# A change to a kernel

A Trainium2 kernel in Tile. Each change is traced through the code before it is run; then its result is given, and at the end why.

## The inputs

From the reference program:

~~~python
D_MODEL = 1024
BATCH = 1
SEQ = 512
DEPTH = 1
LN_EPS = 1e-5
RMS_EPS = 1e-6
GLA_HEADS = 4
GLA_DK = D_MODEL // 2
GLA_DV = D_MODEL
GLA_HK = GLA_DK // GLA_HEADS
GLA_HV = GLA_DV // GLA_HEADS
GLA_GATE_RANK = 16
GLA_TAU = 16.0
GLA_CHUNK = 64
MLA_HEADS = 8
MLA_Q_RANK = 384
MLA_KV_RANK = 256
MLA_NOPE = 128
MLA_ROPE = 64
MLA_V = 128
MLA_QK = MLA_NOPE + MLA_ROPE
ROPE_THETA = 10000.0
Q_BLOCK = 128
D_FF = 4 * D_MODEL
N_BRANCH = 2
DEEPNORM_ALPHA = (2.0 * DEPTH) ** 0.25
DEEPNORM_BETA = (8.0 * DEPTH) ** -0.25
IN_SPLITS = (GLA_DK, GLA_DK, GLA_DV, GLA_DV, GLA_GATE_RANK, MLA_Q_RANK, MLA_KV_RANK + MLA_ROPE, N_BRANCH * D_MODEL)
D_IN = sum(IN_SPLITS)
kernel_name = 'hybrid_gla_mla_deepnorm_block'
~~~

The reference program's inputs, by name, type and shape:

~~~text
x: float32 [1, 512, 1024]
positions: int32 [1, 512]
ln_in_g: float32 [1024]
ln_in_b: float32 [1024]
w_in: float32 [1, 1024, 5840]
w_gla_a2: float32 [1, 16, 512]
b_gla_a2: float32 [1, 512]
gla_norm_g: float32 [1, 1024]
w_o_gla: float32 [1, 1024, 1024]
q_a_norm_g: float32 [1, 384]
w_q_b: float32 [1, 384, 1536]
kv_a_norm_g: float32 [1, 256]
w_kv_b: float32 [1, 256, 2048]
w_o_mla: float32 [1, 1024, 1024]
b_gate: float32 [1, 2048]
w_out: float32 [1, 1024, 1024]
ln1_g: float32 [1, 1024]
ln1_b: float32 [1, 1024]
w_ff1: float32 [1, 1024, 4096]
w_ff2: float32 [1, 4096, 1024]
ln2_g: float32 [1, 1024]
ln2_b: float32 [1, 1024]
~~~

## The kernel

This version passes the check below. Parts that the changes do not touch are left out, as marked.

~~~python
import math
from contextlib import ExitStack
import numpy as np
import concourse.bass as bass
import concourse.tile as tile
from concourse import mybir
from concourse._compat import with_exitstack
F32 = mybir.dt.float32
F32R = mybir.dt.float32r
BF = mybir.dt.bfloat16
I32 = mybir.dt.int32
U8 = mybir.dt.uint8
AF = mybir.ActivationFunctionType
ALU = mybir.AluOpType
AX = mybir.AxisListType
P = 128
T = 512
D = 1024
NT = T // P
NK = D // P
LN_EPS = 1e-5
RMS_EPS = 1e-6
GH = 4
HV = 256
MH = 8
QR = 384
KVR = 256
NOPE = 128
ROPE = 64
HQ = NOPE + ROPE
DFF = 4 * D
ALPHA = 2.0 ** 0.25
C_Q, C_K, C_V, C_R, C_A, C_G = 0, 512, 1024, 2048, 3072, 3792
LAT = 720
LQ = 16
LKV = 400
LKR = 656
MAGIC = 12582912.0
# ... lines 39 to 41 left out
PI_F = float(np.nextafter(np.float32(math.pi), np.float32(0.0)))
LEVELS = (1, 2, 4, 8, 16, 32, 64)
PACK_A = P + 2 * NK
PACK_B = 3 + 2 + NK + GH + 2 * NK + 2 * NK + P + 32
@with_exitstack
def tile_hybrid_block(ctx: ExitStack, tc: tile.TileContext, I, out, dbg=None):
    nc = tc.nc
    dbg = dbg or {}
    consts = ctx.enter_context(tc.tile_pool(name="consts", bufs=1))
    pa = ctx.enter_context(tc.tile_pool(name="pa", bufs=32))
    pb = ctx.enter_context(tc.tile_pool(name="pb", bufs=22))
    sm = ctx.enter_context(tc.tile_pool(name="sm", bufs=4))
    pm = ctx.enter_context(tc.tile_pool(name="pm", bufs=4, space=bass.MemoryType.PSUM))
    px = ctx.enter_context(tc.tile_pool(name="px", bufs=4, space=bass.MemoryType.PSUM))
    uid = [0]
    def nm(s):
        uid[0] += 1
        return f"{s}_{uid[0]}"
    TAG_C = ('h0', 'qn', 'PT1', 'res', 'bc', 'T1', 'T2')
    TAG_W = {'wraw': 3, 'whi': 2, 'wlo': 2}
    def A(shape, dt=F32, n="a"):
        tag, bufs = ("C", 8) if n in TAG_C else (n, TAG_W[n]) if n in TAG_W else ("A", 24)
        return pa.tile(shape, dt, tag=tag, bufs=bufs, name=nm(n))
    def B(shape, dt=F32, n="b"):
        return pb.tile(shape, dt, tag="B", name=nm(n))
    def S(shape, dt=F32, n="s"):
        return sm.tile(shape, dt, tag=n, name=nm(n))
    def MM(n="mm"):
        return pm.tile([P, T], F32, tag="mm", name=nm(n))
    def PX(shape=(P, T), dt=F32, n="px"):
        return px.tile(list(shape), dt, tag="px", name=nm(n))
    def f(ap):
        return ap.bitcast(F32)
    act = nc.scalar.activation
    vtt = nc.vector.tensor_tensor
    vts = nc.vector.tensor_scalar
    stt = nc.vector.scalar_tensor_tensor
    gtt = nc.gpsimd.tensor_tensor
    mm = nc.tensor.matmul
    def bcast_row(name):
        t = A([P, D], F32, "bc")
        src = I[name]
        nc.scalar.dma_start(t, bass.AP(tensor=src.tensor, offset=src.offset, ap=[[0, P], [1, D]]))
        return t
    def split(src, hi, lo, scale=None):
        if scale is None:
            act(hi, src, AF.Copy)
            return vtt(lo, src, f(hi), op=ALU.subtract)
        else:
            act(hi, src, AF.Copy, scale=scale)
            return stt(lo, src, scale, f(hi), op0=ALU.mult, op1=ALU.subtract)
    ca = consts.tile([P, PACK_A], F32, name="ca")
    nc.scalar.dma_start(ca, I["c_pack_a"])
    xt = []
    def load_x(*tts):
        for tt in tts:
            t = A([P, D], F32, "x")
            for c in (slice(0, T), slice(T, D)) if tt == 0 else (slice(0, D),):
                nc.sync.dma_start(t[:, c], I["x"][tt * P:(tt + 1) * P, c])
            xt.append(t)
    load_x(0, 1)
    ident = ca[:, 0:P]
    g_in = ca[:, P:P + NK]
    b_in = ca[:, P + NK:P + 2 * NK]
    mhalf = consts.tile([P, 8], F32, name="mhalf")
    nc.vector.memset(mhalf, -0.5)
    identr = consts.tile([P, P], F32R, name="identr")
    identb = consts.tile([P, P], BF, name="identb")
    negb = consts.tile([P, P], BF, name="negb")
    stream = []
    st = {"dma": 0, "spl": 0, "gates": ()}
    DMA_AHEAD, SPLIT_AHEAD = 2, 1
    def plan(name, c0, n, k_lo=0, k_hi=None, heads=None, res=False, per=2):
        w = I[name]
        K = w.shape[0] // P
        k_hi = K if k_hi is None else k_hi
        idx = []
        for k0 in range(k_lo, k_hi, per):
            nk = min(per, k_hi - k0)
            if heads is None:
                src = w.rearrange("(k p) n -> p k n", p=P)
                dmas = [(slice(0, nk), src[:, k0:k0 + nk, c0:c0 + n], None)]
            else:
                hw, h0, nh = heads
                src = w.rearrange("(k p) (h c) -> p k h c", p=P, c=hw)
                cw = n // nh
                dmas = [(kk, src[:, k0 + kk, h0:h0 + nh, c0:c0 + cw], cw) for kk in range(nk)]
            idx.append(len(stream))
            stream.append({"dmas": dmas, "nk": nk, "n": n, "res": res})
        return {"idx": idx, "nk": k_hi - k_lo, "per": per}
    def pump(i):
        while st["dma"] < min(len(stream), i + 1 + DMA_AHEAD):
            e = stream[st["dma"]]
            st["dma"] += 1
            if "src" in e:
                continue
            raw = A([P, e["nk"], T * 2 // e["nk"]], F32, "wraw")
            for sl, src, cw in e["dmas"]:
                dst = raw[:, sl, :e["n"]]
                if cw is not None:
                    dst = dst.rearrange("p (h c) -> p h c", c=cw)
                nc.sync.dma_start(dst, src)
            e["raw"] = raw
        while st["spl"] < min(len(stream), i + 2 + SPLIT_AHEAD):
            e = stream[st["spl"]]
            if st["spl"] > i + e.get("ahead", SPLIT_AHEAD) and not e["res"]:
                break
            nk, n = e["nk"], e["n"]
            hi, lo = [A([P, nk, T * 2 // nk], F32R, w) for w in HOME["a" if e["res"] else e.get("home", "w")]]
            raw = e["src"]() if "src" in e else e.pop("raw")
            with ExitStack() as gates:
                for g in st["gates"]:
                    gates.enter_context(tc.issue_after(g.ins))
                st["ins"] = act(hi[:, :nk, :n], raw[:, :nk, :n], AF.Copy)
                vtt(lo[:, :nk, :n], raw[:, :nk, :n], f(hi[:, :nk, :n]), op=ALU.subtract)
            st["gates"] = ()
            e["w"] = (hi, lo)
            st["spl"] += 1
    def weights(pl, k):
        per = pl["per"]
        i = pl["idx"][k // per]
        pump(i)
        hi, lo = stream[i]["w"]
        return hi[:, k % per, :], lo[:, k % per, :]
    active = []
    def spawn(g):
        active.append(g)
        return g
    def step(g):
        try:
            next(g)
        except StopIteration:
            active.remove(g)
    WID = [2]
    def tick(width):
        for g in list(active[:width or WID[0]]):
            step(g)
    def finish(*gs):
        while any(g in active for g in gs):
            for g in list(active):
                if g in gs:
                    step(g)
    def part(x, i, c):
        return x[i][:, c] if isinstance(x, tuple) else x[:, i, c]
    def gemm_fm(pl, xs, n, evac, width=None, toks=slice(0, T), accs=None, guard=None):
        na = n // P
        accs = accs or [MM() for _ in range(na)]
        for k in range(pl["nk"]):
            hi, lo = weights(pl, k)
            xh, xl = part(xs[k], 0, toks), part(xs[k], 1, toks)
            first, last = k == 0, k == pl["nk"] - 1
            for a in range(na):
                c = slice(a * P, (a + 1) * P)
                o = accs[a][:, toks]
                mm(o, hi[:, c], xh, start=first, stop=False)
                mm(o, hi[:, c], xl, start=False, stop=False)
                mm(o, lo[:, c], xh, start=False, stop=last)
            if not last:
                tick(width)
        if guard:
            guard()
        if evac is not None:
            for a in range(na):
                evac(a, accs[a])
                if a == na // 2 - 1:
                    pump(pl["idx"][-1] + 1)
        tick(width)
        return accs
    def gemm_tm(pls, xs, n, evac, width=None, tts=range(NT), guard=None, ks=None, accs=None, new=None, fine=False):
        accs = {} if accs is None else accs
        share = n <= 256 and len(pls) == 1 and len(tts) == NT
        nk = pls[0]["nk"]
        for k in ks or range(nk):
            ws = [weights(pl, k) for pl in pls]
            first, last = k == 0, k == nk - 1
            for tt in tts:
                c = slice(tt * P, (tt + 1) * P)
                xh, xl = xs[k][:, 0, c], xs[k][:, 1, c]
                for j, (hi, lo) in enumerate(ws):
                    if first:
                        if share and tt % 2:
                            accs[tt, j] = accs[tt - 1, j][:, 256:]
                        else:
                            accs[tt, j] = (new or MM)()
                    o = accs[tt, j][:, :n]
                    opens = first and not (share and tt % 2)
                    mm(o, xh, hi[:, :n], start=opens, stop=False, skip_group_check=share)
                    mm(o, xh, lo[:, :n], start=False, stop=False, skip_group_check=share)
                    mm(o, xl, hi[:, :n], start=False, stop=last, skip_group_check=share)
                if fine:
                    tick(width)
            if not last and not fine:
                tick(width)
        if evac is None:
            return accs
        if guard:
            guard()
        todo = [(tt, j) for tt in tts for j in range(len(pls))]
        for i, (tt, j) in enumerate(todo):
            evac(tt, j, accs[tt, j])
            if i == len(todo) // 2 - 1:
                pump(pls[-1]["idx"][-1] + 1)
        tick(width)
    half = LAT // 2
    PL = {}
    for i in range(2):
        PL["lat", i] = plan("w_in", C_A + i * half, half, res=True)
    PL["q"] = plan("w_in", C_Q, T)
    PL["k"] = plan("w_in", C_K, T)
    for hp in range(2):
        PL["v", hp] = plan("w_in", C_V + hp * T, T)
        PL["r", hp] = plan("w_in", C_R + hp * T, T)
    def plan_qr(g):
        PL["qr", g] = plan("w_q_b", NOPE, 4 * ROPE, heads=(HQ, 4 * g, 4))
    for br in range(2):
        for mb in range(2):
            PL["g", br, mb] = plan("w_in", C_G + br * D + mb * T, T)
        plan_qr(br)
    def plan_pair(pr):
        PL["qn", pr] = plan("w_q_b", 0, 2 * P, heads=(HQ, 2 * pr, 2))
        PL["kn", pr] = plan("w_kv_b", 0, 2 * P, heads=(2 * P, 2 * pr, 2))
        PL["mv", pr] = plan("w_kv_b", P, 2 * P, heads=(2 * P, 2 * pr, 2))
    PL["yg", 0] = plan("w_o_gla", 0, T)
    plan_pair(0)
    PL["yg", 1] = plan("w_o_gla", T, T)
# ... lines 267 to 269 left out
    for mb in range(2):
        PL["ym", mb] = plan("w_o_mla", mb * T, T)
    def plan_zip(key, specs):
        pls = [{"idx": [], "nk": 8, "per": 2} for _ in specs]
        for k0 in range(0, 8, 2):
            for j, (name, c0, kb, res) in enumerate(specs):
                pls[j]["idx"] += plan(name, c0, T, kb + k0, kb + k0 + 2, res=res)["idx"]
        PL[key] = pls
    plan_zip("out", [("w_out", 0, 0, True), ("w_out", T, 0, True)])
    FC = 4
    F1 = [((0, 4), (4, 2), (6, 2))] + [tuple((b, 2) for b in range(0, 8, 2))] * 2 + [((0, 4), (4, 4))]
    HOMES = "wwrawarawawawa"
    HOME = {"w": ("whi", "wlo"), "r": ("wraw", "wraw"), "a": ("xh", "xl")}
    WIN = (("11", 0, 0), ("21", 0, 1), ("11", 1, 0), ("21", 1, 1), ("T1", 0, 2), ("T1", 1, 2), ("T2", 0, 3), ("T2", 1, 3),
           ("T4", 0, 4), ("T4", 1, 4), ("22", 0, 5), ("22", 1, 5), ("T3", 0, 6), ("T3", 1, 6))
    fb = 0
    for ci in range(FC):
        nb = 8
        for b, w in F1[ci]:
            PL["f1", ci, b] = plan("w_ff1", (fb + b) * P, w * P, res=(ci == 0 and b == 0), per=8 // w)
        if ci < FC - 1:
            PL["f2", ci] = []
            for n, (op, hf, _) in enumerate(WIN):
                PL["f2", ci].append(len(stream))
                stream.append({"src": lambda q=(ci, op, hf): WQ[q], "nk": 2, "n": T, "res": False,
                               "ahead": 2, "home": HOMES[n]})
        else:
            plan_zip("f2last", [("w_ff2", 0, fb, True), ("w_ff2", T, fb, True)])
        fb += nb
    def ln_rows(src, dst, mv, on_act=False):
        bst = S([P, 2, 6], F32, "bst")
        for j in range(2):
            nc.vector.bn_stats(bst[:, j, :], src[:, j * T:(j + 1) * T])
        nc.vector.bn_aggr(mv, bst)
        vts(mv[:, 1:2], mv[:, 1:2], LN_EPS, None, op0=ALU.add)
        gtt(mv[:, 1:2], mv[:, 1:2], mhalf[:, 0:1], op=ALU.pow)
        if on_act:
            nmr = S([P, 1], F32, "nmr")
            stt(nmr, mv[:, 0:1], -1.0, mv[:, 1:2], op0=ALU.mult, op1=ALU.mult)
            act(dst, src, AF.Identity, scale=mv[:, 1:2], bias=nmr)
        else:
            vts(dst, src, mv[:, 0:1], mv[:, 1:2], op0=ALU.subtract, op1=ALU.mult)
    def ln_transpose(rows, g, b, outs, hf, alt=False, n="h0"):
        tk = slice(hf * 256, (hf + 1) * 256)
        for k in range(NK):
            if len(outs) <= k:
                outs.append(A([P, 2, T], F32R, n) if n == "h0" else (B([P, T], F32R, n), B([P, T], F32R, n)))
            p = MM() if alt and k in (4, 5) else PX()
            for i in range(2):
                nc.tensor.transpose(p[:, i * P:(i + 1) * P], rows[2 * hf + i][:, k * P:(k + 1) * P], ident)
            tmp = B([P, 256], F32, "lnt")
            hi, lo = part(outs[k], 0, tk), part(outs[k], 1, tk)
            ha = act(hi, p[:, :256], AF.Identity, scale=g[:, k:k + 1], bias=b[:, k:k + 1])
            if alt and k % 2:
                act(tmp, p[:, :256], AF.Identity, scale=g[:, k:k + 1], bias=b[:, k:k + 1])
            else:
                vts(tmp, p[:, :256], g[:, k:k + 1], b[:, k:k + 1], op0=ALU.mult, op1=ALU.add)
            hd = vtt(lo, tmp, f(hi), op=ALU.subtract)
            if n == "h1":
                st["ln"] = (ha, hd)
            yield hd
    mvin = consts.tile([P, NT, 2], F32, name="mvin")
    hT = []
    def ln_in0():
        for tt in range(2):
            ln_rows(xt[tt], xt[tt], mvin[:, tt, :], on_act=tt == 0)
        yield from ln_transpose(xt, g_in, b_in, hT, 0, alt=True)
    pump(-1)
    last_in = list(ln_in0())[3]
    act(identr, ident, AF.Copy)
    act(identb, ident, AF.Copy)
    cb = consts.tile([P, PACK_B], F32, name="cb")
    nc.scalar.dma_start(cb, I["c_pack_b"])
    cut = np.cumsum([0, 3, 2, NK, GH, 2 * NK, NK, NK, P, 32]).tolist()
    qag, kvg, glg, bga, bgt, ln1g, ln1b, neg, invf = [cb[:, cut[i]:cut[i + 1]] for i in range(9)]
    posi = consts.tile([P, NT], I32, name="posi")
    nc.scalar.dma_start(posi, I["positions"].rearrange("(t p) -> p t", p=P))
    lmask = consts.tile([P, len(LEVELS), 64], U8, name="lmask")
# ... lines 348 to 353 left out
    hbg = consts.tile([P, 2 * NK], F32, name="hbg")
    cs2 = consts.tile([P, NT, ROPE], F32, name="cs2")
    sn2 = consts.tile([P, NT, ROPE], F32, name="sn2")
    def prep():
# ... lines 358 to 361 left out
        posf = consts.tile([P, NT], F32, name="posf")
# ... lines 363 to 365 left out
        for tt in range(NT):
# ... lines 367 to 369 left out
        for sh in (0.0, 0.25):
# ... lines 371 to 386 left out
        yield
    def rope(src, cs, sn, dst, tmp, tmp2):
        vtt(tmp, src, cs, op=ALU.mult)
        vtt(tmp2[..., 0:32], src[..., 32:64], sn[..., 0:32], op=ALU.mult)
        vtt(tmp2[..., 32:64], src[..., 0:32], sn[..., 32:64], op=ALU.mult)
        gtt(dst, tmp, tmp2, op=ALU.add)
    lat = [None] * NT
    def ev_lat(i):
        def e(a, j, ps):
            if lat[a] is None:
                lat[a] = A([P, LAT], F32, "lat")
            if (a + i) % 2 == 0:
                nc.vector.tensor_copy(lat[a][:, i * half:(i + 1) * half], ps[:, :half])
            else:
                act(lat[a][:, i * half:(i + 1) * half], ps[:, :half], AF.Copy)
        return e
    QK = [None] * GH
    def ev_q(a, ps):
        QK[a] = A([P, 2, T], F32, "qk")
        act(QK[a][:, 1, :], ps, AF.Copy, scale=P ** -0.5)
    def ev_k(a, ps):
        nc.vector.tensor_copy(QK[a][:, 0, :], ps)
    qlT, ckT, GL, KKs = [], [], [], []
    aT = B([80, T], F32R, "aT")
    wa = B([80, T], F32R, "wa")
    def rms_T(c0, n, g, outs):
        ss = S([P, NT], F32, "ss")
        for tt in range(NT):
            j = B([P, T], F32, "sqj")
            with tc.issue_after(st["ins"].ins):
                act(j[:, :n], lat[tt][:, c0:c0 + n], AF.Square, accum_out=ss[:, tt:tt + 1])
        vts(ss, ss, 1.0 / n, RMS_EPS, op0=ALU.mult, op1=ALU.add)
        rs = S([P, NT], F32, "rs")
        gtt(rs, ss, mhalf[:, :NT], op=ALU.pow)
        yield
        for tt in range(NT):
            vts(lat[tt][:, c0:c0 + n], lat[tt][:, c0:c0 + n], rs[:, tt:tt + 1], None, op0=ALU.mult)
        yield
        for k in range(n // P):
            p = PX()
            for tt in range(NT):
                nc.tensor.transpose(p[:, tt * P:(tt + 1) * P], lat[tt][:, c0 + k * P:c0 + (k + 1) * P], ident)
            yield
            o = A([P, 2, T], F32R, "latT")
            split(p, o[:, 0, :], o[:, 1, :], scale=g[:, k:k + 1])
            outs.append(o)
    t_ln = [None]
    def latents():
        p = PX()
        for tt in range(NT):
            nc.tensor.transpose(p[:16, tt * P:(tt + 1) * P], lat[tt][:, 0:16], ident)
        act(wa, wa2, AF.Copy)
        vtt(wa[64:80], wa2[64:80], f(wa[64:80]), op=ALU.subtract)
        act(aT, wa2, AF.Copy, scale=0.0)
        yield
        for i in (0, 2):
            act(aT[32 * i:32 * i + 16], p[:16, :], AF.Copy)
        at = B([16, T], F32, "at")
        vtt(at, p[:16, :], f(aT[0:16]), op=ALU.subtract)
        nc.vector.tensor_copy(aT[32:48], at)
        yield
        azs = []
        for h in range(GH):
            z = PX()
            mm(z, wa[:, h * P:(h + 1) * P], aT, start=True, stop=True)
            az = B([P, T], F32, "az")
            last = act(az, z, AF.Abs, bias=bga[:, h:h + 1])
            g = B([P, T], F32, "g")
            vts(g, z, bga[:, h:h + 1], 0.0, op0=ALU.add, op1=ALU.min)
            azs.append(az)
            GL.append(g)
            if h % 2 == 1:
                yield
        with tc.issue_after(last.ins):
            for h in range(GH):
                last = act(azs[h], azs[h], AF.Exp, scale=-1.0)
        yield
        with tc.issue_after(last.ins):
            for h in range(GH):
                last = act(azs[h], azs[h], AF.Ln, bias=1.0)
        t_ln[0] = last
        for h in range(GH):
            gtt(GL[h], GL[h], azs[h], op=ALU.subtract)
        yield
    def latents2():
        yield from rms_T(LQ, QR, qag, qlT)
        yield from rms_T(LKV, KVR, kvg, ckT)
        kr = B([P, NT, ROPE], F32, "kr")
        kt1 = B([P, NT, ROPE], F32, "kt1")
        kt2 = B([P, NT, ROPE], F32, "kt2")
        for tt in range(NT):
            rope(lat[tt][:, LKR:LKR + ROPE], cs2[:, tt, :], sn2[:, tt, :], kr[:, tt, :], kt1[:, tt, :], kt2[:, tt, :])
        yield
        krh = B([P, NT, 2, ROPE], F32R, "krh")
        krl = B([P, NT, 2, ROPE], F32R, "krl")
        nc.gpsimd.memset(f(krl[:, :, 1, :]), 0.0)
        for i in range(2):
            act(krh[:, :, i, :], kr, AF.Copy)
        vtt(krl[:, :, 0, :], kr, f(krh[:, :, 0, :]), op=ALU.subtract)
        yield
        KK = A([P, 2, T], F32R, "KK")
        p = PX(dt=F32R)
        for tt in range(NT):
            nc.tensor.transpose(p[:, tt * P:(tt + 1) * P], krh[:, tt].rearrange("p a b -> p (a b)"), identr)
        act(KK[:, 0, :], f(p), AF.Copy)
        p = PX(dt=F32R)
        for tt in range(NT):
            nc.tensor.transpose(p[:, tt * P:(tt + 1) * P], krl[:, tt].rearrange("p a b -> p (a b)"), identr)
        yield
        act(KK[:, 1, :], f(p), AF.Copy)
        KKs.append(KK)
    def lr(t2, s):
        v = t2[:, 0, :]
        return bass.AP(tensor=v.tensor, offset=v.offset, ap=[v.ap[0], [2 * s, T // (2 * s)], [T + s, 2], [1, s]])
    def pairs(v, s):
        return v.rearrange("p (n two s) -> p n two s", two=2, s=s)
    Vh = [None] * GH
    Rg = [None] * GH
    ogT = [None] * NK
    def proj_v(hp, guard=None):
        hs = (2 * hp, 2 * hp + 1)
        def e(a, j, ps):
            for i, h in enumerate(hs):
                if Vh[h] is None:
                    Vh[h] = (A([P, NT, HV], F32R, "vh"), A([P, NT, HV], F32R, "vl"))
                split(ps[:, i * HV:(i + 1) * HV], Vh[h][0][:, a, :], Vh[h][1][:, a, :])
        gemm_tm([PL["v", hp]], hT, T, e, guard=guard)
    def proj_r(hp):
        hs = (2 * hp, 2 * hp + 1)
        def e(a, j, ps):
            th = B([P, T], F32, "th")
            act(th, ps, AF.Tanh, scale=0.5)
            for i, h in enumerate(hs):
                if Rg[h] is None:
                    Rg[h] = A([P, NT, HV], F32, "rg")
                stt(Rg[h][:, a, :], th[:, i * HV:(i + 1) * HV], 1.0, ps[:, i * HV:(i + 1) * HV],
                    op0=ALU.add, op1=ALU.mult)
        gemm_tm([PL["r", hp]], hT, T, e)
    SS = [None] * GH
    def rows(s):
        return P - s if s >= 32 else P
    def gla_levels(h):
        qk = QK[h]
        QK[h] = None
        rp = A([P, 2, T], F32, "rp")
        nc.vector.tensor_copy(rp[:, 1, :], GL[h])
        nc.gpsimd.memset(rp[:, 0, :], 0.0)
        SD = B([P, NT, P], F32, "SD")
        SDf = SD.rearrange("p t i -> p (t i)")
        s128 = s256 = None
        def advance(s):
            Rv, Pv = pairs(rp[:, 0, :], s), pairs(rp[:, 1, :], s)
            n = T // (2 * s)
            gtt(Rv[:, :, 0, :], Rv[:, :, 0, :], Pv[:, :, 1, s - 1:s].to_broadcast([P, n, s]), op=ALU.add)
            gtt(Pv[:, :, 1, :], Pv[:, :, 1, :], Pv[:, :, 0, s - 1:s].to_broadcast([P, n, s]), op=ALU.add)
        def vec(s):
            E = B([P, T], F32, "E")
            act(pairs(E, s), lr(rp, s), AF.Exp, scale=1.0 / 16.0)
            M = B([P, T], F32, "M")
            vtt(pairs(M, s), pairs(E, s), lr(qk, s), op=ALU.mult)
            if s < 256:
                advance(s)
            return M
# ... lines 550 to 582 left out
        M = vec(2)
# ... lines 584 to 591 left out
        while s < T:
# ... lines 593 to 609 left out
            if s < T:
                M = vec(s)
# ... lines 612 to 622 left out
        def blk(j, i, w):
            if i == j:
                return sd[:, w, i, :]
            if j // 2 == i // 2:
                return s128[:, w, j // 2, :]
            return s256[:, w, j, (i - 2) * P:(i - 1) * P]
        vh, vl = Vh[h]
        ss = S([P, NT], F32, "gss")
        ps = []
# ... lines 632 to 644 left out
        rs = S([P, NT], F32, "grs")
# ... lines 646 to 662 left out
    STAG = 3
    QS = [None] * MH
    scale = HQ ** -0.5
    def mla_qr(g):
        qst = []
        def ev_qr(a, j, ps):
            src = ps[:, :4 * ROPE].rearrange("p (h c) -> p h c", c=ROPE)
            csb = cs2[:, a, None, :].to_broadcast([P, 4, ROPE])
            snb = sn2[:, a, None, :].to_broadcast([P, 4, ROPE])
            t1 = B([P, 4, ROPE], F32, "rt1")
            t2 = B([P, 4, ROPE], F32, "rt2")
            rope(src, csb, snb, t1, t1, t2)
            q2 = B([P, 4, 2, ROPE], F32R, "q2")
            split(t1, q2[:, :, 0, :], q2[:, :, 1, :], scale=scale)
            qst.append(q2)
        gemm_tm([PL["qr", g]], qlT, 4 * ROPE, ev_qr)
        def tr():
            for h in range(4):
                p = PX(dt=F32R)
                for tt in range(NT):
                    nc.tensor.transpose(p[:, tt * P:(tt + 1) * P], qst[tt][:, h].rearrange("p a b -> p (a b)"), identr)
                yield
                q = B([P, T], F32R, "QS")
                act(q, f(p), AF.Copy)
                QS[4 * g + h] = q
        return spawn(tr())
    def mla_pair(pr):
        vt = [None] * NT
        qn = [None] * 2
        kn = [None] * 2
        def ev_v(a, j, ps):
            t = B([P, 2, 256], F32R, "mv")
            split(ps[:, :256], t[:, 0, :], t[:, 1, :])
            vt[a] = t
        def ev_n(dst, sc):
            def e(a, ps):
                dst[a] = A([P, 2, T], F32R, "qn")
                split(ps, dst[a][:, 0, :], dst[a][:, 1, :], scale=sc)
            return e
# ... lines 702 to 705 left out
    def mla_head(h, hl, qn, kn, vt):
        for _ in range((0 if h == MH - 1 else STAG) * hl):
# ... lines 708 to 733 left out
        PT = [A([P, 2, T], F32R, "PT0"), A([P, 2, T], F32R, "PT1"), B([P, 2, 256], F32R, "PT2")]
# ... lines 735 to 766 left out
    def ln_in1():
        for i in range(4):
            if i == 0:
                load_x(2)
            if i == 2:
                load_x(3)
            yield
        with tc.issue_after(last_in.ins):
            for tt in (2, 3):
                ln_rows(xt[tt], xt[tt], mvin[:, tt, :])
        yield
        yield from ln_transpose(xt, g_in, b_in, hT, 1, alt=False)
    t_ln1 = spawn(ln_in1())
    t_prep = None
    for hf in range(2):
        if hf == 1:
            finish(t_ln1)
            t_prep = spawn(prep())
        for i in range(2):
            gemm_tm([PL["lat", i]], hT, half, ev_lat(i), tts=(2 * hf, 2 * hf + 1))
    t_lat = spawn(latents())
    gemm_fm(PL["q"], hT, T, ev_q)
    t_lat2 = spawn(latents2())
    gemm_fm(PL["k"], hT, T, ev_k)
    finish(t_prep, t_lat)
    lv = [False] * GH
    def lane_levels():
        for h in range(GH):
            yield from gla_levels(h)
            lv[h] = True
    def lane_out():
        for h in range(GH):
            yield from gla_out(h)
    t_lv, t_out = spawn(lane_levels()), spawn(lane_out())
    def levels_upto(h):
        while not lv[h]:
            step(t_lv)
    WID[0] = 3
    proj_v(0)
    proj_r(0)
    finish(t_lat2)
    proj_v(1, lambda: levels_upto(1))
    proj_r(1)
    t_gla = [t_lv, t_out]
    gt = [None] * NK
    for br in range(2):
        for mb in range(2):
            def ev_g(a, ps):
                m = mb * 4 + a
                if gt[m] is None:
                    gt[m] = A([P, 2, T], F32, "gt")
                act(gt[m][:, br, :], ps, AF.Tanh, scale=0.5, bias=hbg[:, br * NK + m:br * NK + m + 1])
            gemm_fm(PL["g", br, mb], hT, T, ev_g)
        mla_qr(br)
    hT = None
    def y_gla(mb):
        def ev_y(a, ps):
            g = gt[mb * 4 + a]
            stt(g[:, 0, :], g[:, 0, :], 1.0, ps, op0=ALU.add, op1=ALU.mult)
        gemm_fm(PL["yg", mb], ogT, T, ev_y)
    mT = []
    def y_mla(mb, guard=None):
        def ev_y2(a, ps):
            g = gt[mb * 4 + a]
            stt(g[:, 1, :], g[:, 1, :], 1.0, ps, op0=ALU.add, op1=ALU.mult)
            vtt(g[:, 0, :], g[:, 0, :], g[:, 1, :], op=ALU.add)
            m = A([P, 2, T], F32R, "mT")
            st["om"] = split(g[:, 0, :], m[:, 0, :], m[:, 1, :], scale=0.5)
            mT.append(m)
        gemm_fm(PL["ym", mb], omT_lazy, T, ev_y2, guard=guard)
    class Lazy:
        def __getitem__(self, h):
            while omT[h] is None:
                tick(2)
            return omT[h]
# ... lines 842 to 849 left out
    t1, mv = mla_pair(1)
    mv(lambda: finish(*t0))
    t2, mv = mla_pair(2)
    mv(lambda: finish(*t1))
    t3, mv = mla_pair(3)
    mv(lambda: finish(*t2))
    y_mla(0)
    res = []
    def residual():
        for tt in range(NT):
# ... lines 860 to 865 left out
        act(bg, bg, AF.Copy, scale=ALPHA)
        act(bb, bb, AF.Copy, scale=ALPHA)
# ... lines 868 to 870 left out
        for tt in range(NT):
# ... lines 872 to 876 left out
    def ev_res(a, j, ps):
        vtt(res[a][:, j * T:(j + 1) * T], ps, res[a][:, j * T:(j + 1) * T], op=ALU.add)
    acc01 = {}
    t_res = spawn(residual())
    def out_early():
        gemm_tm(PL["out"], mT, T, None, tts=(0, 1), ks=range(4), accs=acc01, new=PX)
    y_mla(1, out_early)
    h1T = []
    def ln1(hf):
        for tt in (2 * hf, 2 * hf + 1):
            mv = S([P, 2], F32, "mv")
            ln_rows(res[tt], res[tt], mv)
        yield
        for k, _ in enumerate(ln_transpose(res, ln1g, ln1b, h1T, hf, n="h1")):
            if k % 2:
                yield
# ... lines 893 to 909 left out
        for tt in range(NT):
# ... lines 911 to 914 left out
    def ln2(tt, bst=None):
# ... lines 916 to 924 left out
        for j in range(2):
            c = slice(j * T, (j + 1) * T)
            stt(r[:, c], r[:, c], mv[:, 0:1], bg[:, c], op0=ALU.subtract, op1=ALU.mult)
            stt(r[:, c], r[:, c], mv[:, 1:2], bb[:, c], op0=ALU.mult, op1=ALU.add)
            nc.sync.dma_start(out[tt * P:(tt + 1) * P, c], r[:, c])
        yield
    def win_load(ci):
        w2 = I["w_ff2"].rearrange("(k p) n -> p k n", p=P)
        for op, i, j in (("12", 0, 1), ("11", 0, 0), ("22", 1, 1), ("21", 1, 0)):
            for hf in range(2):
                t = A([P, 2, T], F32, "wq")
                k0 = 8 * ci + 4 * hf + i
                nc.gpsimd.dma_start(t, w2[:, k0:k0 + 3:2, j * T:(j + 1) * T])
                WQ[ci, op, hf] = t
    def win_sums(ci):
        def held(*a, **kw):
            with ExitStack() as gates:
                if "ev" in st:
                    gates.enter_context(tc.issue_after(st["ev"].ins))
                vtt(*a, **kw)
        for hf in range(2):
            q12 = WQ.pop((ci, "12", hf))
            t1 = WQ[ci, "T1", hf] = A([P, 2, T], F32, "T1")
            held(t1, q12, WQ[ci, "11", hf], op=ALU.subtract)
            yield
            held(q12, WQ[ci, "22", hf], q12, op=ALU.subtract)
            WQ[ci, "T3", hf] = q12
            yield
            t2 = WQ[ci, "T2", hf] = A([P, 2, T], F32, "T2")
            held(t2, q12, WQ[ci, "11", hf], op=ALU.add)
            yield
    def win_hid(R, ops):
        a11, a12, a21, a22 = R[:, 0, :256], R[:, 1, :256], R[:, 0, 256:], R[:, 1, 256:]
        X = A([P, 4, 256], F32, "hx")
        vtt(X[:, 0], a21, a22, op=ALU.add)
        vtt(X[:, 1], X[:, 0], a11, op=ALU.subtract)
        yield
        vtt(X[:, 2], a12, X[:, 1], op=ALU.subtract)
        vtt(X[:, 3], a11, a21, op=ALU.subtract)
        yield
        xh, xl = A([P, 4, 256], F32R, "xh"), A([P, 4, 256], F32R, "xl")
        split(X, xh, xl)
        yield
        t = B([P, 2, 256], F32R, "a22")
        split(a22, t[:, 0], t[:, 1])
        ops[2], ops[3], ops[5], ops[6] = [(xh[:, i], xl[:, i]) for i in range(4)]
        ops[4] = (t[:, 0], t[:, 1])
        yield
    def win_f2(ci, hid):
        bank = {}
        for n, (op, hf, ph) in enumerate(WIN):
            i = PL["f2", ci][n]
            pump(i)
            hi, lo = stream[i]["w"]
            for pp in range(2):
                for t in range(2):
                    key = ({3: 0, 6: 0, 5: 2}.get(ph, ph), t)
                    opens = key not in bank
                    if opens:
                        bank[key] = (PX if key[0] < 2 else MM)()
                    o, c = bank[key], slice(t * P, (t + 1) * P)
                    while ph not in hid[2 * hf + pp]:
                        tick(4)
                    xh, xl = hid[2 * hf + pp][ph]
                    mm(o, xh[:, c], hi[:, pp], start=opens, stop=False, skip_group_check=True)
                    mm(o, xh[:, c], lo[:, pp], start=False, stop=False, skip_group_check=True)
                    mm(o, xl[:, c], hi[:, pp], start=False, stop=hf == 1 and pp == 1, skip_group_check=True)
                tick(4)
            if n in (5, 6):
                t2, q21 = WT.pop((ci, n - 5))
                vtt(t2, t2, q21, op=ALU.subtract)
                WQ[ci, "T4", n - 5] = t2
            if hf == 1:
                for t in range(2):
                    o = bank[{3: 0, 6: 0, 5: 2}.get(ph, ph), t]
                    e = B([P, T], F32, "ev")
                    st["ev"] = act(e, o, AF.Copy, scale=-1.0 if ph == 4 else 1.0)
                    for tt, j in (((0, 0),), ((0, 0),), ((2, 1),), ((0, 1),), ((2, 0),), ((0, 1),), ((2, 0), (2, 1)))[ph]:
                        nc.gpsimd.dma_start(res[tt + t][:, j * T:(j + 1) * T], e, accum_op=ALU.add)
            if n == 9 and ci + 1 < FC - 1:
                win_load(ci + 1)
    WQ, WT = {}, {}
    for ci in range(FC):
# ... lines 1008 to 1012 left out
        def ev_h(a, ps):
            r = B([P, T], F32, "relu")
            act(r, ps, AF.Relu)
            if win:
# ... lines 1017 to 1019 left out
                R = ops["R"]
# ... lines 1021 to 1032 left out
        for b, w in F1[ci]:
            if ci == 0 and b == 0:
                gemm_fm(PL["f1", ci, b], h1T, T, ev_h, toks=slice(256, T), accs=accs)
                t_r1 = spawn(residual1())
            else:
                gemm_fm(PL["f1", ci, b], h1T, w * P, ev_h, width=2)
            if win and b == 0:
                t_ws = spawn(win_sums(ci))
        if ci == 0:
            finish(t_r1)
        if win:
            finish(t_ws)
            for hf in range(2):
                WT[ci, hf] = (WQ[ci, "T2", hf], WQ[ci, "21", hf])
            win_f2(ci, hid)
        else:
            bg, bb = bcast_row("ln2_g"), bcast_row("ln2_b")
            gemm_tm(PL["f2last"], hid, T, ev_res, tts=(0, 1))
            spawn(ln2(0))
            spawn(ln2(1))
            gemm_tm(PL["f2last"], hid, T, ev_res, tts=(2,))
            spawn(ln2(2))
            tt, r, bst = 3, res[3], S([P, 4, 6], F32, "bst4")
            for c0, n in ((0, T), (T, 256), (T + 256, 256)):
                acc = MM()[:, :n]
                ws = slice(c0 % T, c0 % T + n)
# ... lines 1059 to 1069 left out
_FLAT = {
# ... lines 1071 to 1076 left out
    def cols(name):
        return np.asarray(inputs[name]).reshape(-1, P).T
# ... lines 1079 to 1093 left out
def kernel(**inputs):
# ... lines 1095 to 1099 left out
    for name, a in _host(inputs).items():
        arrays[f"in_{name}_dram"] = a
        aps[name] = nc.dram_tensor(f"in_{name}_dram", a.shape, mybir.dt.from_np(a.dtype), kind="ExternalInput").ap()
    o = nc.dram_tensor("out_0_dram", (T, D), F32, kind="ExternalOutput").ap()
# ... lines 1104 to 1108 left out
~~~

## The check

Each version is built for the chip and then run in the instruction-level simulator with its race detector on. The run must end, and the outputs must be finite and agree with the reference within bounds. A version can fail by a data race, a semaphore race, a deadlock, NaN or inf, wrong values, a read of memory that it has not written, or a refusal by the build. The simulator fills memory that was never written with NaN and refuses most reads of bytes that still belong to an earlier tile. Tile gives a tile its slot at its first write; tiles of one tag take their slots in the order in which the code first writes them, while other ready work may be reordered; a deadlock over slots is found when the kernel is built.

## Change 1, to the kernel above

~~~diff
--- before.py
+++ after.py
@@ -242,15 +242,25 @@
             if i == len(todo) // 2 - 1:
                 pump(pls[-1]["idx"][-1] + 1)
         tick(width)
+    VHOMES = "wawawawawawawa"
+    HOMES = "wwrawarawawawa"
     half = LAT // 2
     PL = {}
     for i in range(2):
         PL["lat", i] = plan("w_in", C_A + i * half, half, res=True)
     PL["q"] = plan("w_in", C_Q, T)
     PL["k"] = plan("w_in", C_K, T)
+    WQ = {}
+    HOME = {"w": ("whi", "wlo"), "r": ("wraw", "wraw"), "a": ("xh", "xl")}
+    VR = (("11", 0), ("21", 1), ("t1", 2), ("t2", 3), ("22", 5), ("t4", 4), ("t3", 6))
+    def plan_src(key, seq, homes):
+        PL[key] = []
+        for n, op in enumerate(seq):
+            PL[key].append(len(stream))
+            stream.append({"src": lambda q=(key, op): WQ[q], "nk": 2, "n": T, "res": False, "ahead": 2,
+                           "home": homes[n]})
     for hp in range(2):
-        PL["v", hp] = plan("w_in", C_V + hp * T, T)
-        PL["r", hp] = plan("w_in", C_R + hp * T, T)
+        plan_src(("vr", hp), [(op, hf) for op, _ in VR for hf in range(2)], VHOMES)
     def plan_qr(g):
         PL["qr", g] = plan("w_q_b", NOPE, 4 * ROPE, heads=(HQ, 4 * g, 4))
     for br in range(2):
@@ -278,8 +288,6 @@
     plan_zip("out", [("w_out", 0, 0, True), ("w_out", T, 0, True)])
     FC = 4
     F1 = [((0, 4), (4, 2), (6, 2))] + [tuple((b, 2) for b in range(0, 8, 2))] * 2 + [((0, 4), (4, 4))]
-    HOMES = "wwrawarawawawa"
-    HOME = {"w": ("whi", "wlo"), "r": ("wraw", "wraw"), "a": ("xh", "xl")}
     WIN = (("11", 0, 0), ("21", 0, 1), ("11", 1, 0), ("21", 1, 1), ("T1", 0, 2), ("T1", 1, 2), ("T2", 0, 3), ("T2", 1, 3),
            ("T4", 0, 4), ("T4", 1, 4), ("22", 0, 5), ("22", 1, 5), ("T3", 0, 6), ("T3", 1, 6))
     fb = 0
@@ -288,11 +296,7 @@
         for b, w in F1[ci]:
             PL["f1", ci, b] = plan("w_ff1", (fb + b) * P, w * P, res=(ci == 0 and b == 0), per=8 // w)
         if ci < FC - 1:
-            PL["f2", ci] = []
-            for n, (op, hf, _) in enumerate(WIN):
-                PL["f2", ci].append(len(stream))
-                stream.append({"src": lambda q=(ci, op, hf): WQ[q], "nk": 2, "n": T, "res": False,
-                               "ahead": 2, "home": HOMES[n]})
+            plan_src(("f2", ci), [(op, hf) for op, hf, _ in WIN], HOMES)
         else:
             plan_zip("f2last", [("w_ff2", 0, fb, True), ("w_ff2", T, fb, True)])
         fb += nb
@@ -309,7 +313,7 @@
             act(dst, src, AF.Identity, scale=mv[:, 1:2], bias=nmr)
         else:
             vts(dst, src, mv[:, 0:1], mv[:, 1:2], op0=ALU.subtract, op1=ALU.mult)
-    def ln_transpose(rows, g, b, outs, hf, alt=False, n="h0"):
+    def ln_transpose(rows, g, b, outs, hf, alt=False, n="h0", raws=None):
         tk = slice(hf * 256, (hf + 1) * 256)
         for k in range(NK):
             if len(outs) <= k:
@@ -317,7 +321,12 @@
             p = MM() if alt and k in (4, 5) else PX()
             for i in range(2):
                 nc.tensor.transpose(p[:, i * P:(i + 1) * P], rows[2 * hf + i][:, k * P:(k + 1) * P], ident)
-            tmp = B([P, 256], F32, "lnt")
+            if raws is None:
+                tmp = B([P, 256], F32, "lnt")
+            else:
+                if k % 2 == 0:
+                    raws.append(B([P, 2, 256], F32, "hraw"))
+                tmp = raws[-1][:, k % 2]
             hi, lo = part(outs[k], 0, tk), part(outs[k], 1, tk)
             ha = act(hi, p[:, :256], AF.Identity, scale=g[:, k:k + 1], bias=b[:, k:k + 1])
             if alt and k % 2:
@@ -329,11 +338,11 @@
                 st["ln"] = (ha, hd)
             yield hd
     mvin = consts.tile([P, NT, 2], F32, name="mvin")
-    hT = []
+    hT, hraw = [], ([], [])
     def ln_in0():
         for tt in range(2):
             ln_rows(xt[tt], xt[tt], mvin[:, tt, :], on_act=tt == 0)
-        yield from ln_transpose(xt, g_in, b_in, hT, 0, alt=True)
+        yield from ln_transpose(xt, g_in, b_in, hT, 0, alt=True, raws=hraw[0])
     pump(-1)
     last_in = list(ln_in0())[3]
     act(identr, ident, AF.Copy)
@@ -503,25 +512,109 @@
     Vh = [None] * GH
     Rg = [None] * GH
     ogT = [None] * NK
-    def proj_v(hp, guard=None):
+    hops, NB = [], 2
+    def h_sums():
+        for p in range(4):
+            (a11, a12), (a21, a22) = [(hraw[i][p][:, 0], hraw[i][p][:, 1]) for i in range(2)]
+            X = A([P, 4, 256], F32, "hx")
+            vtt(X[:, 0], a21, a22, op=ALU.subtract)
+            vtt(X[:, 1], X[:, 0], a11, op=ALU.subtract)
+            yield
+            vtt(X[:, 2], a12, X[:, 1], op=ALU.add)
+            vtt(X[:, 3], a11, a21, op=ALU.subtract)
+            yield
+            ops = {0: hT[2 * p][:, :, :256], 1: hT[2 * p + 1][:, :, :256], 4: hT[2 * p + 1][:, :, 256:]}
+            ops = {ph: (x[:, 0], x[:, 1]) for ph, x in ops.items()}
+            if p >= NB:
+                ah, al = A([P, 4, 256], F32R, "sh"), A([P, 4, 256], F32R, "sl")
+            for i in range(2):
+                c = slice(2 * i, 2 * i + 2)
+                xh, xl = (ah[:, c], al[:, c]) if p >= NB else (B([P, 2, 256], F32R, "sh"), B([P, 2, 256], F32R, "sl"))
+                split(X[:, c], xh, xl)
+                ops[(2, 5)[i]], ops[(3, 6)[i]] = (xh[:, 0], xl[:, 0]), (xh[:, 1], xl[:, 1])
+                yield
+            hops.append(ops)
+    def vr_load(hp, op, j, hf):
+        c0 = (C_V, C_R)[j[1]] + hp * T
+        w = I["w_in"].rearrange("(k p) n -> p k n", p=P)
+        k0 = 4 * hf + j[0]
+        src = w[:, k0:k0 + 3:2, c0:c0 + T]
+        key = (("vr", hp), (op, hf))
+        if key in WQ:
+            nc.gpsimd.dma_start(WQ[key], src, accum_op=ALU.add)
+        else:
+            WQ[key] = A([P, 2, T], F32, "wq")
+            nc.sync.dma_start(WQ[key], src)
+    def vr_move(hp, a, b, hf):
+        WQ[("vr", hp), (b, hf)] = WQ[("vr", hp), (a, hf)]
+    def vr_pre(hp, n):
+        B11, B12, B21, B22 = (0, 0), (0, 1), (1, 0), (1, 1)
+        for hf in range(2):
+            for at, op, j in ((-6 + hf, "11", B11), (-4 + hf, "21", B21), (-2 + hf, "t2", B22), (0 + hf, "t2", B12),
+                              (2 + hf, "t2", B11), (5 + hf, "22", B22)):
+                if n == at:
+                    vr_load(hp, op, j, hf)
+            for at, a, op, j in ((0 + hf, "11", "t1", B12), (6 + hf, "t2", "t4", B21), (9 + hf, "22", "t3", B12)):
+                if n == at:
+                    vr_move(hp, a, op, hf)
+                    vr_load(hp, op, j, hf)
+    def proj_vr(hp, width=None):
         hs = (2 * hp, 2 * hp + 1)
-        def e(a, j, ps):
+        def v_out(a, x, y, op):
+            t = B([P, T], F32, "vt")
+            vtt(t, x, y, op=op)
             for i, h in enumerate(hs):
                 if Vh[h] is None:
                     Vh[h] = (A([P, NT, HV], F32R, "vh"), A([P, NT, HV], F32R, "vl"))
-                split(ps[:, i * HV:(i + 1) * HV], Vh[h][0][:, a, :], Vh[h][1][:, a, :])
-        gemm_tm([PL["v", hp]], hT, T, e, guard=guard)
-    def proj_r(hp):
-        hs = (2 * hp, 2 * hp + 1)
-        def e(a, j, ps):
-            th = B([P, T], F32, "th")
-            act(th, ps, AF.Tanh, scale=0.5)
+                split(t[:, i * HV:(i + 1) * HV], Vh[h][0][:, a, :], Vh[h][1][:, a, :])
+        def r_out(a, x, y):
+            t, th = B([P, T], F32, "vt"), B([P, T], F32, "th")
+            vtt(t, x, y, op=ALU.subtract)
+            act(th, t, AF.Tanh, scale=0.5)
             for i, h in enumerate(hs):
                 if Rg[h] is None:
                     Rg[h] = A([P, NT, HV], F32, "rg")
-                stt(Rg[h][:, a, :], th[:, i * HV:(i + 1) * HV], 1.0, ps[:, i * HV:(i + 1) * HV],
-                    op0=ALU.add, op1=ALU.mult)
-        gemm_tm([PL["r", hp]], hT, T, e)
+                c = slice(i * HV, (i + 1) * HV)
+                stt(Rg[h][:, a, :], th[:, c], 1.0, t[:, c], op0=ALU.add, op1=ALU.mult)
+        b, es = {}, {}
+        def keep(t, y):
+            es[t] = B([P, T], F32, "e5")
+            act(es[t], y, AF.Copy)
+        for n in range(14):
+            ph, hf = VR[n // 2][1], n % 2
+            i = PL["vr", hp][n]
+            pump(i)
+            hi, lo = stream[i]["w"]
+            bk = "a" if ph in (0, 3, 6) else "b"
+            for t in range(2):
+                if hf == 0 and ph in (0, 1, 2, 4):
+                    b[bk, t] = MM()
+                o, c = b[bk, t], slice(t * P, (t + 1) * P)
+                for pp in range(2):
+                    xh, xl = hops[2 * hf + pp][ph]
+                    first = hf == 0 and pp == 0 and ph in (0, 1, 2, 4)
+                    mm(o, xh[:, c], hi[:, pp], start=first, stop=False, skip_group_check=True)
+                    mm(o, xh[:, c], lo[:, pp], start=False, stop=False, skip_group_check=True)
+                    mm(o, xl[:, c], hi[:, pp], start=False, stop=hf == 1 and pp == 1, skip_group_check=True)
+                if hf == 1:
+                    x, y = b["a", t], b.get(("b", t))
+                    if ph == 0 or ph == 3:
+                        keep(t, x)
+                    elif ph == 1:
+                        v_out(t, es[t], y, ALU.add)
+                    elif ph == 2:
+                        keep(2 + t, y)
+                    elif ph == 5:
+                        r_out(t, y, es[t])
+                    elif ph == 4:
+                        keep(t, y)
+                    elif ph == 6:
+                        r_out(2 + t, es[2 + t], x)
+                        v_out(2 + t, x, es[t], ALU.add)
+                tick(width)
+            vr_pre(hp, n)
+            if hp == 0 and n >= 8:
+                vr_pre(1, n - 14)
     SS = [None] * GH
     def rows(s):
         return P - s if s >= 32 else P
@@ -775,7 +868,7 @@
             for tt in (2, 3):
                 ln_rows(xt[tt], xt[tt], mvin[:, tt, :])
         yield
-        yield from ln_transpose(xt, g_in, b_in, hT, 1, alt=False)
+        yield from ln_transpose(xt, g_in, b_in, hT, 1, alt=False, raws=hraw[1])
     t_ln1 = spawn(ln_in1())
     t_prep = None
     for hf in range(2):
@@ -785,10 +878,13 @@
         for i in range(2):
             gemm_tm([PL["lat", i]], hT, half, ev_lat(i), tts=(2 * hf, 2 * hf + 1))
     t_lat = spawn(latents())
+    t_hs = spawn(h_sums())
     gemm_fm(PL["q"], hT, T, ev_q)
     t_lat2 = spawn(latents2())
+    for n in range(-6, 0):
+        vr_pre(0, n)
     gemm_fm(PL["k"], hT, T, ev_k)
-    finish(t_prep, t_lat)
+    finish(t_prep, t_lat, t_hs)
     lv = [False] * GH
     def lane_levels():
         for h in range(GH):
@@ -802,11 +898,10 @@
         while not lv[h]:
             step(t_lv)
     WID[0] = 3
-    proj_v(0)
-    proj_r(0)
+    proj_vr(0)
     finish(t_lat2)
-    proj_v(1, lambda: levels_upto(1))
-    proj_r(1)
+    levels_upto(1)
+    proj_vr(1)
     t_gla = [t_lv, t_out]
     gt = [None] * NK
     for br in range(2):
@@ -935,7 +1030,7 @@
                 t = A([P, 2, T], F32, "wq")
                 k0 = 8 * ci + 4 * hf + i
                 nc.gpsimd.dma_start(t, w2[:, k0:k0 + 3:2, j * T:(j + 1) * T])
-                WQ[ci, op, hf] = t
+                WQ[("f2", ci), (op, hf)] = t
     def win_sums(ci):
         def held(*a, **kw):
             with ExitStack() as gates:
@@ -943,15 +1038,15 @@
                     gates.enter_context(tc.issue_after(st["ev"].ins))
                 vtt(*a, **kw)
         for hf in range(2):
-            q12 = WQ.pop((ci, "12", hf))
-            t1 = WQ[ci, "T1", hf] = A([P, 2, T], F32, "T1")
-            held(t1, q12, WQ[ci, "11", hf], op=ALU.subtract)
-            yield
-            held(q12, WQ[ci, "22", hf], q12, op=ALU.subtract)
-            WQ[ci, "T3", hf] = q12
-            yield
-            t2 = WQ[ci, "T2", hf] = A([P, 2, T], F32, "T2")
-            held(t2, q12, WQ[ci, "11", hf], op=ALU.add)
+            q12 = WQ.pop((("f2", ci), ("12", hf)))
+            t1 = WQ[("f2", ci), ("T1", hf)] = A([P, 2, T], F32, "T1")
+            held(t1, q12, WQ[("f2", ci), ("11", hf)], op=ALU.subtract)
+            yield
+            held(q12, WQ[("f2", ci), ("22", hf)], q12, op=ALU.subtract)
+            WQ[("f2", ci), ("T3", hf)] = q12
+            yield
+            t2 = WQ[("f2", ci), ("T2", hf)] = A([P, 2, T], F32, "T2")
+            held(t2, q12, WQ[("f2", ci), ("11", hf)], op=ALU.add)
             yield
     def win_hid(R, ops):
         a11, a12, a21, a22 = R[:, 0, :256], R[:, 1, :256], R[:, 0, 256:], R[:, 1, 256:]
@@ -993,7 +1088,7 @@
             if n in (5, 6):
                 t2, q21 = WT.pop((ci, n - 5))
                 vtt(t2, t2, q21, op=ALU.subtract)
-                WQ[ci, "T4", n - 5] = t2
+                WQ[("f2", ci), ("T4", n - 5)] = t2
             if hf == 1:
                 for t in range(2):
                     o = bank[{3: 0, 6: 0, 5: 2}.get(ph, ph), t]
@@ -1043,7 +1138,7 @@
         if win:
             finish(t_ws)
             for hf in range(2):
-                WT[ci, hf] = (WQ[ci, "T2", hf], WQ[ci, "21", hf])
+                WT[ci, hf] = (WQ[("f2", ci), ("T2", hf)], WQ[("f2", ci), ("21", hf)])
             win_f2(ci, hid)
         else:
             bg, bb = bcast_row("ln2_g"), bcast_row("ln2_b")
~~~

### Trace

1. Hunks in order.
 - `VHOMES`, `WQ`, `HOME`, `VR` and `plan_src` are added. Each hp gets 14 stream entries in place of the V and R plans.
 - The f2 plan is rebuilt with `plan_src`, and its keys become `("f2", ci), (op, hf)`.
 - `ln_transpose(raws=)` keeps the fp32 transposes: 8 `hraw` tiles of tag B, [P,2,256].
 - `h_sums` adds `hx` (A), four B tiles for each of p=0,1, and two A tiles for each of p=2,3.
 - `vr_load`, `vr_move` and `vr_pre` add `wq` tiles of tag A, DMA loads and accumulating DMAs.
 - `proj_vr` replaces `proj_v` and `proj_r`: MM banks, B tiles `e5`/`vt`/`th`, A tiles `vh`/`vl`/`rg`.
 - `h_sums` is spawned, `vr_pre(0, -6..-1)` is called before the K gemm, and `levels_upto(1)` moves from a guard to before `proj_vr(1)`.
 - The `WQ` keys are renamed in `win_load`, `win_sums`, `win_f2` and the T2/21 save.

2. Is the algebra right? a11 and a12 are tokens 0..255 with even and odd k. `h_sums` gives X0=a21-a22, X1=X0-a11, X2=a12+X1, X3=a11-a21. The weights are t1=b11+b12, t2=b11+b12+b22, t4=t2+b21, t3=b22+b12.
 - V low is P1+P2, which is `v_out(t, es[t], y, ALU.add)` at ph 1.
 - R low is X0·t1 + X2·b22 - (a11·b11 + X1·t2) = (X0-X1)(b11+b12) + a12·b22 - a11·b11 = a11·b12 + a12·b22. Correct.
 - R high is X0·t1 - U3, and V high is U3 + a22·t4. With U3 = a11·b11 + X1·t2 + X3·t3 both expand correctly.
 - `ops[(2, 5)[i]]` and `ops[(3, 6)[i]]` name X0, X2 and X1, X3. No wrong value here.

3. Does each accumulation precede its split? `pump(i)` splits through i+2.
 - t1 hf0 is entry 4, split by pump at n=2; its move and add ran after n=0, and the 11 split was traced earlier.
 - t2 hf0 (entry 6) is split at n=4; its last add is at n=2.
 - 22 (entry 8) is split at n=6 and loaded at n=5. t4 (entry 10) is split at n=8 and moved at n=6. t3 (entry 12) is split at n=10 and moved at n=9.
 - hp 1's 11 hf0 (entry 14) is split at hp 0's n=12; `vr_pre(1, n - 14)` loads it at n=8.
 - hp 0's entries 0..2 are loaded by the six early calls before the K gemm pumps them. Closed.

4. Are the DMAs legal? Accumulation is on `nc.gpsimd`, and the Trainium skill's DMA page allows accumulate only on SWDGE and asks for a wait between accesses of the same bytes. All of these go to one Tile tile, so the write dependencies supply the waits. `nc.sync` does plain loads only. Closed.

5. PSUM: bank a opens at ph 0 and takes ph 3 and 6 without start. Bank b opens at ph 1, 2 and 4; ph 5 adds onto ph 2. Each [P,512] tile is a whole bank and opens with start=True, so the zero-region rule is met. Two a banks plus two b banks make four MM slots; the ph-1 banks are read by `v_out` before ph 2 needs slots. Closed.

6. Can a lane see half-written V? `Vh[h]` becomes non-None at n=3, while parts 2 and 3 come only at n=13, with ticks between. Before, the evacuations were uninterrupted. The start condition of `gla_out` and the yields of `gla_levels` are left out, so this stays open as a possible early read.

7. Tag B during `latents` and `h_sums`. By latents' fourth step: 6 to 8 `hraw`, `aT` and `wa` 2, `az` 4, `g` 4, first `sh`/`sl` up to 4. That is at or near 22, and `aT`/`wa` then free without a later B tile. No cycle is shown.

8. Tag A has 24 slots, `("A", 24)`, and no printed line raises that. Which new tiles live long? `ah, al = A(...)` for p=2,3 gives 4 tiles. `hops` serves both hp, so they stay until the last ph-6 matmul of `proj_vr(1)`. `wq` tiles last from load through their final reuse (11→t1, t2→t4, 22→t3). Odd entries have home "a", two A tiles each.

9. Sum at hp 0, after n=13, before `gla_out` can consume all of V. `latT` 3+2=5, `KK` 1, `sh`/`sl` 4, `Vh` 4, `Rg` 2: 16. Unfinished heads still hold `QK`, one each, and the running head holds an `rp` [P,2,T]. `s256[:, w, j, ...]` is indexed as 1024 words, so its likely home is A, though its creation is unseen. That is about 4 or 5 more: 20 or 21. `vr_pre(1, -6..-1)` adds two each of 11, 21, t2: 6, less the 11s already split but moved to t1 later, so still held. Total 26 or 27. Some relief may come if `gla_out(0)` frees `Vh[0]` before it needs an A tile.

10. Sum at hp 1, n=9, where `r_out` first writes `Rg[2]` and `Rg[3]`. `latT` 5, `KK` 1, `sh`/`sl` 4, `Vh[2..3]` 4, `Rg[2..3]` 2: 16. Heads 0 and 1, even if finished, leave two `ogT` k-blocks each; their tag is unseen but each [P,2,T] fits A: 4. Heads 2 and 3 hold `QK` or score tiles, at least one each: 2. `wq` for 22/t3 2 and t4 2: 4, though some t4 may be already split. `xh`/`xl` of entry 9 or 11: 2. Total 28 against 24. If heads 0 and 1 have not started `gla_out`, they hold more, not less.

11. Can waiting resolve that? The `sh`/`sl` slots free only after ph 6, whose entry 13 has home "a" and needs `xh`/`xl`, first written later in the same tag. The `latT` slots free only in the MLA phase, behind these MM banks. The `wq` slots free by splits that themselves need A tiles. First writes in one tag follow code order, so a blocked `vh`, `rg` or `wq` blocks those later tiles as well. The removed guard placed `levels_upto(1)` immediately before the old V(1) evacuation, a sign that the old code was already near the 24-slot limit. The waits form a cycle unless unseen lanes release much earlier than estimated.

12. Key renames: `win_load` writes `("f2", ci), (op, hf)`, and `plan_src`, `win_sums`, the T4 store and the T2/21 save all use it. The printed uses agree. `WQ, WT = {}, {}` later rebinds `WQ`, and the lambdas read it late; vr entries are done by then. Closed.

13. Weighing: arithmetic, load order and banks hold. The strongest fault is slot exhaustion in tag A, which the build would meet as a cycle. The early read of partial V or R is possible but rests on unseen lines. The count in steps 9 and 10 uses some estimates, so doubt remains. The forecast is a deadlock over A slots.

Verdict before the run: it deadlocks (chance of passing: 36 in 100).

### Result

The version deadlocked.

~~~text
DeadlockException: Deadlock detected!
Tile wraw_522_2442 (needed by I-2443, InstDMACopy from kernel.py::143) is waiting for a slot of tag 'wraw' of pool 'pa' (bufs=3); all of that tag's slots are held by wraw_492_2291, wraw_500_2331, wraw_516_2403.
Tile mm_380_1812 (needed by I-1813, InstMatmult from kernel.py::596) is waiting for a slot of tag 'mm' of pool 'pm' (bufs=4); all of that tag's slots are held by mm_184_987, mm_192_1016, mm_317_1545, mm_375_1790.
Tile whi_398_1888 (needed by I-1890, InstActivation from kernel.py::155) is waiting for a slot of tag 'whi' of pool 'pa' (bufs=2); all of that tag's slots are held by whi_339_1623, whi_373_1786.
Tile xl_323_1565 (needed by I-1567, InstTensorTensor from kernel.py::156) is waiting for a slot of tag 'A' of pool 'pa' (bufs=24); all of that tag's slots are held by KK_210_1100, latT_161_868, latT_168_899, latT_170_921, latT_185_994, latT_193_1023, qk_134_758, qk_135_760, rg_294_1448, rg_295_1450, s256_319_1555, sd_318_1552, sh_158_845, sh_179_952, sl_159_846, sl_180_953, vh_229_1182, vh_231_1186, vl_230_1183, vl_232_1187, wq_270_1345, wq_289_1432, wq_310_1512, xh_322_1564.
If the tiles on a line above must be live at the same time, raise bufs= for their tag or give some of them another tag.
  line 1199, in kernel: with _tile.TileContext(nc, schedule_with_timeline_sim=True) as tc:
~~~

## Trying a fix

Step 9 found this fault at hp 0, short of its predicted end at n=13. The split of entry 13 wants `xl_323`; all 24 A slots are held: `KK` 1, `latT` 5, `qk` 2, `rg` 2, `sd` and `s256` 2, `sh`/`sl` 4, `vh`/`vl` 4, `wq` 3, `xh` 1. The `wraw`, `mm` and `whi` lines are later work behind it. Heads 0 and 1 have released their `qk`, yet one score pair is held, so `gla_out(0)` likely ran before n=13 wrote its token parts 2 and 3: step 6. The repair must cut A demand and order the lanes. The old V and R plans lived in `whi`/`wlo`, one split ahead; `wraw` is idle.

~~~diff
--- before.py
+++ after.py
@@ -243,5 +243,5 @@
                 pump(pls[-1]["idx"][-1] + 1)
         tick(width)
-    VHOMES = "wawawawawawawa"
+    VHOMES = "wwwwwwwwwwwwww"
     HOMES = "wwrawarawawawa"
     half = LAT // 2
@@ -254,12 +254,12 @@
     HOME = {"w": ("whi", "wlo"), "r": ("wraw", "wraw"), "a": ("xh", "xl")}
     VR = (("11", 0), ("21", 1), ("t1", 2), ("t2", 3), ("22", 5), ("t4", 4), ("t3", 6))
-    def plan_src(key, seq, homes):
+    def plan_src(key, seq, homes, ahead=2):
         PL[key] = []
         for n, op in enumerate(seq):
             PL[key].append(len(stream))
-            stream.append({"src": lambda q=(key, op): WQ[q], "nk": 2, "n": T, "res": False, "ahead": 2,
+            stream.append({"src": lambda q=(key, op): WQ[q], "nk": 2, "n": T, "res": False, "ahead": ahead,
                            "home": homes[n]})
     for hp in range(2):
-        plan_src(("vr", hp), [(op, hf) for op, _ in VR for hf in range(2)], VHOMES)
+        plan_src(("vr", hp), [(op, hf) for op, _ in VR for hf in range(2)], VHOMES, ahead=1)
     def plan_qr(g):
         PL["qr", g] = plan("w_q_b", NOPE, 4 * ROPE, heads=(HQ, 4 * g, 4))
@@ -544,5 +544,5 @@
             nc.gpsimd.dma_start(WQ[key], src, accum_op=ALU.add)
         else:
-            WQ[key] = A([P, 2, T], F32, "wq")
+            WQ[key] = A([P, 2, T], F32, "wraw" if op == "22" or (op, hf) == ("t2", 0) else "wq")
             nc.sync.dma_start(WQ[key], src)
     def vr_move(hp, a, b, hf):
@@ -614,6 +614,6 @@
                 tick(width)
             vr_pre(hp, n)
-            if hp == 0 and n >= 8:
-                vr_pre(1, n - 14)
+            if hp == 0 and n == 12:
+                vr_pre(1, -6)
     SS = [None] * GH
     def rows(s):
@@ -887,11 +887,18 @@
     finish(t_prep, t_lat, t_hs)
     lv = [False] * GH
+    ov = [False] * GH
+    fed = [False] * 2
     def lane_levels():
         for h in range(GH):
+            while h > 1 and not fed[1]:
+                yield
             yield from gla_levels(h)
             lv[h] = True
     def lane_out():
         for h in range(GH):
+            while not fed[h // 2]:
+                yield
             yield from gla_out(h)
+            ov[h] = True
     t_lv, t_out = spawn(lane_levels()), spawn(lane_out())
     def levels_upto(h):
@@ -900,7 +907,14 @@
     WID[0] = 3
     proj_vr(0)
+    fed[0] = True
     finish(t_lat2)
     levels_upto(1)
+    while not ov[1]:
+        step(t_out)
+    for n in range(-5, 0):
+        vr_pre(1, n)
     proj_vr(1)
+    fed[1] = True
+    finish(t_lv, t_out)
     t_gla = [t_lv, t_out]
     gt = [None] * NK
~~~

Splits leave A for two `whi` and two `wlo` slots; three `wq` tiles per hp use `wraw`. Counted in code order, A peaks near 23 of 24 at n=9 of either hp, with heads 0 and 1 finished between them and heads 2 and 3 held back. `fed` keeps `gla_out` off half-written V and R. Risks: the assumed two-slot `ogT` per head, left-out A tiles in `gla_out`, 22 B slots, and later lines relying on lanes still running. Chance of passing: 66 in 100.

The patched version passed the check.

The run confirms that A, B and PSUM slots suffice for the check; it was not made on a chip. The patch cures the slot fault and keeps the seven-product form. It gives up deeper split-ahead, most of the early loads for hp 1, and the overlap of heads 2 and 3 with `proj_vr(1)`; `finish(t_lv, t_out)` also ends both lanes before the gate gemms, with which they could overlap before. That `gla_out(0)` ran early, whose `qk` tiles remain, and the `ogT` count are guesses at left-out lines; no hunk, the `fed` gates included, was tested alone.

## Why change 1 failed

The deciding rule, first writes in code order within a tag's slots, comes from the check's statement: a tile needed to release others must find a slot that can be freed by work that does not wait for that tile. Here `xl_323` finds none: `vh`/`vl` and `rg` still wait for their token parts 2 and 3 from n=13, which needs this split, and `sh`/`sl` wait for matmuls of `proj_vr(1)`. Before the change the V and R weights went through `wraw`, `whi` and `wlo`, with no `sh`/`sl` or `wq` in A during this phase, so `latT` and `KK` could wait there for the later MLA code.

On a chip. The build stops while the instructions are being ordered, so no program exists and nothing reaches a chip.

The trace in hindsight. The forecast was right. One sentence of step 11 is too broad: "The `wq` slots free by splits that themselves need A tiles" holds only for the odd entries, since `VHOMES` sends the even ones to `whi` and `wlo`. Step 10 also counts two t4 `wq` tiles at n=9, though entries 10 and 11 are split by the pumps at n=8 and n=9, before `r_out`; without them its total is 26, still above 24. Its "`xh`/`xl` of entry 9 or 11: 2" is too low by two: at the first `r_out` entry 9 is still needed for the matmuls of t=1 and entry 11 is already split, so four are live. Steps 9 and 11 decided it: the 16 that step 9 sums first stands in the message, and step 11 names entry 13's `xh`/`xl`. The stop likely comes at hp 0 before n=13, so the "Total 28 against 24" at hp 1 was never reached. Step 9's home for `s256` was a guess, confirmed; `sd` is in A too. Step 11's "near the 24-slot limit" for the old code stays a guess. Step 6's early read rests on the left-out `gla_out`, and the build stopped before it could show; the patched version keeps the lane off it with `while not fed[h // 2]`, so its pass does not tell whether the hazard was real.

To carry over. When a projection's weights and sums move into a shared slot tag, list every holder at each split that a later matmul needs, including finished results such as `latT` that wait for a later phase, and ask whether any can be released before that matmul, or whether the new tiles can use slots of another tag that stand idle in that phase.
